# A change to a kernel

A Trainium2 kernel in raw Bass. Each change is traced through the code before it is run; then its result is given, and at the end why.

## The inputs

From the reference program:

~~~python
D_MODEL = 1024
BATCH = 1
SEQ = 256
DEPTH = 2
DEC_BATCH = 1
DEC_SEQ = 512
PAST_LEN = 128
PLE_DIM = 256
HG_WIDTH = D_MODEL // 2
HG_HEADS = 4
HG_DK = HG_WIDTH // HG_HEADS
HG_DV = HG_WIDTH // HG_HEADS
HG_CHUNK = 64
LB_FLOOR = 1e-30
DA_WIDTH = D_MODEL // 2
DA_HEADS = 4
DA_DV = DA_WIDTH // DA_HEADS
DA_DH = DA_DV // 2
Q_BLOCK = 128
D_FF = 2816
CONV_W = 3
ROPE_THETA = 10000.0
EPS = 1e-6
IN_COLS = 5 * HG_WIDTH + 3 * DA_WIDTH + 2 * D_MODEL
kernel_name = "hybrid_hgrn2_diffattn_encoder"
_drawn_inputs = setup_inputs
def setup_inputs(seed: int = 0) -> dict:
    key = jax.random.key(seed)
    ks = jax.random.split(key, 24)
    def nrm(k, shape, s):
        return s * jax.random.normal(k, shape, jnp.float32)
    def gain(k, shape):
        return 1.0 + 0.05 * jax.random.normal(k, shape, jnp.float32)
    return {
        "x_prompt": nrm(ks[0], (BATCH, SEQ, D_MODEL), 1.0),
        "x_sample": nrm(ks[1], (DEC_BATCH, DEC_SEQ, D_MODEL), 1.0),
        "p_prompt": nrm(ks[2], (DEPTH, BATCH, SEQ, PLE_DIM), 1.0),
        "p_sample": nrm(ks[3], (DEPTH, DEC_BATCH, DEC_SEQ, PLE_DIM), 1.0),
        "w_in": nrm(ks[4], (DEPTH, D_MODEL, IN_COLS), D_MODEL ** -0.5),
        "hgrn_lb_logits": nrm(ks[5], (DEPTH, 2, HG_WIDTH), 0.1),
        "hgrn_gnorm": gain(ks[6], (DEPTH, HG_DV)),
        "diff_lambda": nrm(ks[7], (DEPTH, 4, DA_DH), 0.1),
        "diff_subln": gain(ks[8], (DEPTH, DA_DV)),
        "w_branch_a": nrm(ks[9], (DEPTH, HG_WIDTH, D_MODEL), HG_WIDTH ** -0.5),
        "w_branch_b": nrm(ks[10], (DEPTH, DA_WIDTH, D_MODEL), DA_WIDTH ** -0.5),
        "w_out": nrm(ks[11], (DEPTH, D_MODEL, D_MODEL), D_MODEL ** -0.5),
        "norm_mix_pre": gain(ks[12], (DEPTH, D_MODEL)),
        "norm_mix_post": gain(ks[13], (DEPTH, D_MODEL)),
        "w_up": nrm(ks[14], (DEPTH, D_MODEL, 2 * D_FF), D_MODEL ** -0.5),
        "conv_w": nrm(ks[15], (DEPTH, CONV_W, 2 * D_FF), CONV_W ** -0.5),
        "conv_b": nrm(ks[16], (DEPTH, 2 * D_FF), 0.01),
        "w_down": nrm(ks[17], (DEPTH, D_FF, D_MODEL), D_FF ** -0.5),
        "norm_ffn_pre": gain(ks[18], (DEPTH, D_MODEL)),
        "norm_ffn_post": gain(ks[19], (DEPTH, D_MODEL)),
        "w_ple": nrm(ks[20], (DEPTH, PLE_DIM, D_MODEL), PLE_DIM ** -0.5),
        "w_ple_gate": nrm(ks[21], (DEPTH, D_MODEL, D_MODEL), D_MODEL ** -0.5),
        "norm_ple": gain(ks[22], (DEPTH, D_MODEL)),
    }
def setup_inputs(seed=0):
    import zlib
    import numpy as np
    out = dict(_drawn_inputs(seed))
    spreads = {}
    factors = {'hgrn_lb_logits': 21.666, 'conv_b': 5.339}
    for name, (base, spread) in spreads.items():
        noise = np.random.default_rng([zlib.crc32(name.encode()), seed]).standard_normal(out[name].shape)
        drawn = base * np.exp(spread * noise) if base else spread * noise
        out[name] = jnp.asarray(drawn.astype(out[name].dtype))
    for name, factor in factors.items():
        out[name] = (out[name] * factor).astype(out[name].dtype)
    return out
~~~

## The kernel

This version passes the check below. Parts that the changes do not touch are left out, as marked.

~~~python
import math
from contextlib import ExitStack
import concourse.bass as bass
from concourse import mybir
ALU = mybir.AluOpType
ACT = mybir.ActivationFunctionType
F32 = mybir.dt.float32
F32R = mybir.dt.float32r
U8 = mybir.dt.uint8
AX_X = mybir.AxisListType.X
P = 128
DEPTH = 2
TP, TS = 256, 512
T = TP + TS
NT = T // P
D = 1024
KD = D // P
HW = 512
NH = 4
DA_DH = 64
# ... lines 21 to 25 left out
HALVES = ((0, TP), (TP, TS))
# ... lines 27 to 32 left out
SEQ_OF = [(0, TP)] * (TP // P) + [(TP, TS)] * (TS // P)
ISLOTS = 2048
HP, QR = P // 2, P // 4
# ... lines 36 to 47 left out
U_UP = 32
U_DN = 54
N_DN = 42
U_PE = U_DN + N_DN
U_PG = U_PE + 2
N_UNITS = U_PG + 4
HF = NFF // 2
# ... lines 55 to 68 left out
class Steps:
    def __init__(self, sem, names, credit=0):
        self.sem, self.names, self.n, self.credit = sem, list(names), len(names), credit
        self.index = {s: i for i, s in enumerate(self.names)}
        assert len(self.index) == self.n
        self.next = 0
    def step(self, name):
        assert self.names[self.next] == name, (self.names[self.next], name)
        self.next = (self.next + 1) % self.n
        return self.sem, 1
    def at(self, it, name):
        return it * self.n + (self.index[name] + 1 + self.credit)
# ... lines 81 to 125 left out
def product(n):
    q, i = divmod(n, 6)
    return q, 2 * i, 2 if i < 5 else 1
# ... lines 129 to 134 left out
STREAMED = [n for n in range(N_DN) if W_OF[n // 6]]
# ... lines 136 to 145 left out
def gla_names():
    act = ["km0", "dg"] + [f"km{l}" for l in range(1, NL)] + ["x7s", "x7p", "x8f", "x8b"]
# ... lines 148 to 166 left out
def build(nc, x_in, p_in, w_in, lb_logits, gnorm, lam_in, subln, w_a, w_b, w_out, n_mix_pre, n_mix_post,
          w_up, conv_p, w_down, n_ffn_pre, n_ffn_post, w_ple, w_ple_gate, n_ple, ident_in, masks_in,
          rope_in, out):
    with ExitStack() as ctx:
# ... lines 171 to 217 left out
        hT_hi, h_off, _ = put("hT_hi", [P, KD, T], F32R)
        hT_lo, _, h_end = put("hT_lo", [P, KD, T], F32R)
# ... lines 220 to 230 left out
        Qb, KS, QP, F, TOT, AT, AX, vN, gT, FZ, vD, KM0, KM1 = stack(m_off, m_end, [
            ("Qb", [P, T], F32), ("KS", [P, 2, T], F32), ("QP", [P, 2, T], F32), ("F", [P, 2, T], F32),
            ("TOT", [P, 2 * T], F32), ("AT", [P, NT, P], F32), ("AX", [P, len(PAIRS), P], F32),
# ... lines 234 to 237 left out
        O1, ab1 = AX[:, 0:NT, :], view(AX[:], 0, [[1, T]])
# ... lines 239 to 245 left out
        HN = put("HN", [P, KD, T], F32, m_off)[0]
# ... lines 247 to 253 left out
        mT_hi, mT_lo, GT, BT1, BT2 = stack(m_off, m_end, [
            ("mT_hi", [P, KD, T], F32R), ("mT_lo", [P, KD, T], F32R), ("GT", [P, 2, 2, T], F32),
            ("BT1", [P, T], F32), ("BT2", [P, T], F32)])
        Y0w = put("Y0w", [P, NT, 512], F32, m_off + 2 * KD * T * 4)[0]
        TMP = put("TMP", [P, D], F32, m_off + 2 * KD * T * 4 + NT * 512 * 4)[0]
# ... lines 259 to 264 left out
        TW, BW_ = (put(n, [P, HF, 512], F32, h_off + half * 2 * KD * TH * 4)[0] for n, half in (("TW", 1), ("BW", 0)))
        for half in range(2):
            hG.append(stack(h_off + half * 2 * KD * TH * 4, h_end, [(f"hG{half}_hi", [P, KD, TH], F32R), (f"hG{half}_lo", [P, KD, TH], F32R)]))
# ... lines 268 to 275 left out
        GB, AB = (0, 1, 2), (3, 4, 5)
        JK = put("JK", [P, 512], F32, m_end - 2048)[0]
        ps = ctx.enter_context(nc.psum_tensor("ps", [P, 8, 512], F32))
# ... lines 279 to 292 left out
        w_lo = sem("unit_low_part")
# ... lines 294 to 305 left out
        z_out = sem("projection_out_of_psum")
# ... lines 307 to 321 left out
        G_key = steps("gla_keys", ["k0", "k1", "ks", "qp"])
        G_tot = steps("gla_totals", [f"tot{l + 1}" for l in range(NL)])
        G_act, G_dve, G_pe = steps("gla_act", ga), steps("gla_dve", gd), steps("gla_pe", gp)
# ... lines 325 to 332 left out
        ab_act = steps("ab_act", [f"h{c}" for c in range(KD)])
        ab_dve = steps("ab_dve", [f"l{c}" for c in range(KD)])
# ... lines 335 to 405 left out
        def unit(L, j, i=None, each=2):
            n, half = L * N_UNITS + j, L * ((U_DN + N_UNITS - U_PG) // 2) + (j - (U_PG - U_DN if j >= U_PG else 0)) // 2
            turn = (j + L + (j >= U_PG)) % 2
            return (n, half, j % 2, turn) if i is None else (n + i * each, half + i * (each // 2), j % 2, turn)
        def rows(w, L, k0, nk, c0, nc_):
            return w[bass.ds(L, 1), k0 * P:(k0 + nk) * P, bass.ds(c0, nc_)].rearrange("o (k p) n -> p (o k) n", p=P)
        def entry(L, j):
            return L * N_IN + j
# ... lines 414 to 417 left out
        def ph_slot(hi_or_lo, n):
            if n == N_DN - 1:
                return (PZ_hi, PZ_lo)[hi_or_lo][:]
            return (PH_hi, PH_lo)[hi_or_lo][:, n % 2, 0:product(n)[2]]
        def ring_at(L, n):
            return (n + 2 * (L + 1)) % 4 * 1024
        def ring(L, w, n):
            return view(w[:], ring_at(L, n), [[1, product(n)[2] * 512]])
# ... lines 426 to 433 left out
        def sum_operand(name, x, k):
            if name in SUM:
                return SUM[name][x][:, k, :]
            row, half = {"A11": (0, 0), "A12": (4, 0), "S3": (0, 1), "A22": (4, 1)}[name]
            return (hT_hi, hT_lo)[x][:, row + k, half * TH:(half + 1) * TH]
# ... lines 439 to 452 left out
        def w_source(n):
            q, k0, nk = product(n)
            if q in SUM_W:
                return view((BW_ if q in (3, 4) else TW)[:], k0 * 512, [[1, nk * 512]])
            return piece(STREAMED.index(n), nk)
        def a_source(n):
            q, k0, nk = product(n)
            return prod[:, A_OF[q][0], A_OF[q][1], k0:k0 + nk, :]
        def up_out(j, gv, t0, tn):
            return view(ps[:], (4 * (j % 2) + 2 * gv) * 512 + TO + t0, [[1, tn]]) if j < N0 else U[:, j % 2, gv, t0:t0 + tn]
        def gate_tokens(a, k, t):
            return hG[t // HT][a][:, k, t % HT * P:(t % HT + 1) * P]
        def gate_unit(j):
            return IN_UNITS[j][0] is None
        def token_unit(j):
            return not gate_unit(j) and IN_UNITS[j][1] == TOKEN_U
        def stored(L, j):
            return entry(L, j) * 16 + 32
# ... lines 471 to 476 left out
        def _(sp):
# ... lines 478 to 498 left out
            for L in range(DEPTH):
                for j, (h, u) in enumerate(IN_UNITS):
                    if h is None:
                        load(unit(L, j), [rows(w_in, L, 0, KD, 8 * HW + u * 256, 256)])
                    else:
                        load(unit(L, j), [rows(w_in, L, 0, KD, h * P + g * HW, P) for g in GROUPS[u]])
# ... lines 505 to 516 left out
                for j in range(NFF):
                    load(unit(L, U_UP + j), [rows(w_up, L, 0, KD, j * P + half, P) for half in (0, FF)])
                for r in range(PIECES):
                    if r < 4:
                        sp.wait_ge(w_lo, unit(L, U_UP + NFF - 2 + r // 2)[0] + (1 + CREDIT))
                    elif STREAMED[r - 4] // 6 in SUM_W:
# ... lines 523 to 525 left out
                    if r < len(STREAMED):
                        q, k0, nk = product(STREAMED[r])
                        src = rows(w_down, L, W_OF[q][0] * HF + k0, nk, W_OF[q][1] * 512, 512)
# ... lines 529 to 536 left out
        def _(pe):
            mm = nc.tensor.matmul
            pe.wait_ge(id_ld, 16)
            PASSES = ((0, 0), (0, 1), (1, 0))
            hT, mT, PH, PT, W = (hT_hi, hT_lo), (mT_hi, mT_lo), (PH_hi, PH_lo), (PT_hi, PT_lo), (whi, wlo)
            def unit_ready(u):
                pe.wait_ge(w_lo, u[0] + (1 + CREDIT))
            def feature_block(rhs, s, chunks, banks, ready=None):
                n = len(chunks) * 3
                i = 0
                for w0, k in chunks:
                    if ready:
                        ready(k)
                    for a, b in PASSES:
                        for (t0, tn), bank in zip(HALVES, banks):
                            ins = mm(ps[:, bank, 0:tn], W[b][:, s, w0:w0 + P], rhs[a][:, k, t0:t0 + tn],
# ... lines 553 to 555 left out
            def token_chunks(lhs, s, chunks, first, last, counter, names, free, ready):
                for i, (w, k) in enumerate(chunks):
                    ready(k)
                    for t in range(NT):
                        if free and first and i == 0:
                            free(t)
                        for q, (a, b) in enumerate(PASSES):
                            end = last and i == len(chunks) - 1 and q == 2
                            ins = mm(ps[:, t, :], lhs[a][:, k, t * P:(t + 1) * P],
                                     W[b][:, s, w * 512:(w + 1) * 512], start=(first and i == 0 and q == 0), stop=end)
# ... lines 566 to 568 left out
            def turn_sum(L, i):
# ... lines 570 to 573 left out
                elif i in (4, 5):
# ... lines 575 to 581 left out
            def quarter_product(L, j, name):
                a, w, bank = {"P1": ("A11", "B11", 0), "P5": ("S1", "T1", 2), "P6": ("S2", "T2", 0), "P2": ("A12", "B21", 1),
                              "P7": ("S3", "T3", 0), "P3": ("S4", "B22", 2), "P4": ("A22", "N4", 0)}[name]
                opens, ends = name in ("P1", "P5", "P2"), name != "P4"
                for k in range(4):
                    for i, (x, y) in enumerate(PASSES):
                        ins = mm(ps[:, 4 * (j % 2) + bank, 0:TH], quarter(L, W[y], j, (w,))[:, 0, k * P:(k + 1) * P], sum_operand(a, x, k),
# ... lines 589 to 593 left out
            def up_quarters(L, j):
                def low_ready(name):
                    part = next(p for p in q_parts[j] if name in p)
                    pe.wait_ge(q_lo.sem, q_lo.at(L, f"{part}{j}"))
# ... lines 598 to 634 left out
            def up_block(w, b, bank, between):
                for k in range(KD):
                    between(k)
                    for i, (x, y) in enumerate(PASSES):
                        for half in range(2):
                            ins = mm(ps[:, bank + half, (TO, 0)[half]:(TO, 0)[half] + TH], W[y][:, w[3], b * 1024 + k * P:b * 1024 + (k + 1) * P],
                                     hT[x][:, k, half * TH:(half + 1) * TH], start=(k == 0 and i == 0), stop=(k == KD - 1 and i == 2))
# ... lines 642 to 660 left out
            def gla_diagonal(it):
# ... lines 662 to 664 left out
                for c in range(NT):
                    for r in range(4):
                        at, t0 = GB[1] * 512 + 256 + c * P + r * QR, c * P + r * QR
                        ins = mm(tile_rows(r, at, QR), KQ[:, t0:t0 + QR], Qb[:, t0:t0 + QR], start=True, stop=True)
                ins.then_inc(*G_pe.step("diag"))
            def tile_rows(r, at, n):
                return ps[r * n:(r + 1) * n, at // 512, at % 512:at % 512 + n]
            def gla_level(it, l):
                h = LEVELS[l]
                pe.wait_ge(G_act.sem, G_act.at(it, f"km{l}"))
                if l:
                    pe.wait_ge(G_dve.sem, G_dve.at(it, f"uq{l - 1}"))
                else:
                    pe.wait_ge(G_key.sem, G_key.at(it, "qp"))
                    if it:
                        pe.wait_ge(G_out.sem, G_out.at(it - 1, "ab1"))
                for i, c in enumerate((2, 3, 4, 5, 0, 1) if l % 2 else range(NT)):
                    if i == 4:
                        if l:
                            pe.wait_ge(G_dve.sem, G_dve.at(it, f"cp{l - 1}"))
                        else:
                            pe.wait_ge(G_act.sem, G_act.at(it, "dg"))
                    at = GB[1] * 512 + 256 + c * P if l % 2 else GB[0] * 512 + c * P
                    n = HP if h == HP else QR
                    for r in range(P // n):
                        s0, t = c * P + r * n, r ^ 1 if h == n else r
                        queries = QP[:, t % 2, c * P + t * n:c * P + (t + 1) * n] if h == n else \
                            view(QP[:], c * P + t * n, [[2 * h, n // (2 * h)], [T + h, 2], [1, h]])
                        ins = mm(tile_rows(r, at + t * n, n), KM[l % 2][:, s0:s0 + n], queries, start=True, stop=True)
                ins.then_inc(*G_pe.step(f"lv{l}"))
            def gla_near(it):
                pe.wait_ge(G_dve.sem, G_dve.at(it, f"uq{NL - 1}"))
                for i, (s, t) in enumerate(NEAR):
                    d = FW if s < t else BW
                    if i == 4:
                        pe.wait_ge(G_dve.sem, G_dve.at(it, f"cp{NL - 1}"))
                    o = ps[:, GB[2], i * P:(i + 1) * P] if i < 4 else ps[:, GB[1], (i - 2) * P:(i - 1) * P]
                    ins = mm(o, KS[:, d, s * P:(s + 1) * P], QP[:, 1 - d, t * P:(t + 1) * P], start=True, stop=True)
                    if i in (3, 5):
                        ins.then_inc(*G_pe.step("lv7s" if i == 3 else "lv7p"))
            def gla_far(it):
                pe.wait_ge(G_dve.sem, G_dve.at(it, "uq7"))
                for i, (s, t) in enumerate(FAR):
                    if i % 2:
# ... lines 709 to 716 stand in the diff
            def gla_out(it):
                pe.wait_ge(s_v, it * 16 + 16)
                pe.wait_ge(G_act.sem, G_act.at(it, "x8b"))
                for c in range(NT):
                    o = ps[:, GB[c // 4], (c % 4) * P:(c % 4 + 1) * P]
                    others = [(i, s) for i, (s, t) in enumerate(PAIRS) if t == c]
                    mm(o, AT[:, c, :], vN[:, c, :], start=True, stop=False)
                    for n, (i, s) in enumerate(others):
                        ins = mm(o, AX[:, i, :], vN[:, s, :], start=False, stop=(n == len(others) - 1))
                ins.then_inc(*G_pe.step("o"))
            def out_transposes(dve_steps, pe_steps, it, o, banks):
                for c in range(NT):
                    if c in (0, 4):
                        pe.wait_ge(dve_steps.sem, dve_steps.at(it, f"on{3 if c == 0 else 5}"))
                    ins = nc.tensor.transpose(ps[:, banks[c // 4], (c % 4) * P:(c % 4 + 1) * P], o[:, c, :], ident[:])
                    if c in (3, 5):
                        ins.then_inc(*pe_steps.step(f"tro{c // 4}"))
            def att_scores(it, q):
                k0, kn = SEQ_OF[q]
                if q == 0:
                    pe.wait_ge(A_rope.sem, A_rope.at(it, "radd"))
                    if it:
                        pe.wait_ge(A_act.sem, A_act.at(it - 1, "ab1"))
                else:
                    pe.wait_ge(A_act.sem, A_act.at(it, f"e{q - 1}_1"))
                for m in range(2):
                    rows_ = slice(m * DA_DH, (m + 1) * DA_DH)
                    ins = mm(ps[:, AB[m], 0:kn], QK[rows_, 0, q * P:(q + 1) * P], QK[rows_, 1, k0:k0 + kn], start=True, stop=True)
                ins.then_inc(*A_pe.step(f"sc{q}"))
            def att_turn_weights(it, q):
                pe.wait_ge(A_dve.sem, A_dve.at(it, f"al{q}"))
                if q:
                    pe.wait_ge(A_act.sem, A_act.at(it, f"oc{q - 1}"))
                elif it:
                    pe.wait_ge(G_out.sem, G_out.at(it - 1, "ab0"))
                for j in range(SEQ_OF[q][1] // P):
                    ins = nc.tensor.transpose(ps[:, AB[2], j * P:(j + 1) * P], PR[:, q % 2, 0, j * P:(j + 1) * P], ident[:])
                ins.then_inc(*A_pe.step(f"tra{q}"))
            def att_values(it, q):
                k0, kn = SEQ_OF[q]
                pe.wait_ge(A_act.sem, A_act.at(it, f"at{q}"))
                if q == 0:
                    pe.wait_ge(s_vd, it * 16 + 16)
                for j in range(kn // P):
                    ins = mm(ps[:, AB[2], 0:P], At[:, q % 2, j * P:(j + 1) * P], vD[:, k0 // P + j, :],
                             start=(j == 0), stop=(j == kn // P - 1))
                ins.then_inc(*A_pe.step(f"av{q}"))
            def token_tile(w, t, banks):
                o = ps[:, (banks[0][0], banks[0][1], banks[1][0])[t // 2], (t % 2) * 256:(t % 2 + 1) * 256]
                for k in range(KD):
                    for i, (x, y) in enumerate(PASSES):
                        ins = mm(o, hT[x][:, k, t * P:(t + 1) * P], view(W[y][:], w[3] * ISLOTS + k * P, [[1024, 2], [1, P]]),
# ... lines 769 to 775 stand in the diff
                if token:
# ... lines 777 to 788 stand in the diff
                    ins.then_inc(z_last, 1)
            def mixers(L, h):
                it = L * NH + h
# ... lines 792 to 799 stand in the diff
                    att_scores(it, 0)
                    gla_diagonal(it)
                side(PRE)
                for k in range(NL):
                    if k + 1 < NT:
                        att_scores(it, k + 1)
                    gla_level(it, k)
                    if k < NT:
                        att_turn_weights(it, k)
                    side(1 + k)
                    if k < NT:
                        att_values(it, k)
                gla_near(it)
                side(TAIL)
                gla_far(it)
                out_transposes(A_dve, A_pe, it, O2, (AB[0], AB[1]))
                side(TAIL + 1)
                gla_out(it)
                side(TAIL + 2)
                if following:
                    gla_diagonal(it + 1)
                side(TAIL + 3)
                out_transposes(G_out, G_tro, it, O1, (AB[2], GB[0]))
                if following:
                    att_scores(it + 1, 0)
                side(TAIL + 4)
            for L in range(DEPTH):
                def first_tile(t):
                    if t == 0:
                        unit_ready(unit(L, 0))
                    if L:
                        pe.wait_ge(pg_act.sem, pg_act.at(L - 1, f"s1_{t // 2}"))
                    pe.wait_ge(n1["dve"].sem, n1["dve"].at(L, f"lo{t}_1"))
                    token_tile(unit(L, 0), t, ((0, 1), (2, 3)))
                if L == 0:
                    norm_transposes(n1, L, tiles=(0, 1), buffers=hw)
                for t in range(NT):
                    first_tile(t)
                    if t + 2 < NT:
                        norm_transposes(n1, L, tiles=(t + 2,), buffers=hw)
                if L:
                    pe.wait_ge(pg_act.sem, pg_act.at(L - 1, f"s1_{NT - 1}"))
                for u in range(1, DENSE):
                    b0 = 4 * (u % 2)
                    for q in range(4):
                        if u >= 2 and q % 2 == 0:
                            pe.wait_ge(z_out, entry(L, u - 2) * 4 + q + 2)
                        project(unit(L, u), q, token_unit(u), ((b0, b0 + 1), (b0 + 2, b0 + 3)))
                for h in range(NH):
                    mixers(L, h)
                for i in range(2):
                    it = L * 2 + i
                    for u in range(2):
                        w = unit(L, U_BR + u, i)
                        unit_ready(w)
                        for b in range(2):
                            pe.wait_ge(br_dve.sem, br_dve.at(it, f"tb10_{b}") if u else br_dve.before(it, f"tb11_{b}"))
                            split = (lambda k: pe.wait_ge(ab_dve.sem, ab_dve.at(L, f"l{k}"))) if (u, b) == (0, 0) else None
                            feature_block(hT, w[3], [(k * 256 + b * P, k) for k in range(4)], (4 * b, 4 * b + 1), split)
                            ins = feature_block(hT, w[3], [(1024 + k * 256 + b * P, 4 + k) for k in range(4)], (4 * b + 2, 4 * b + 3), split)
# ... lines 860 to 867 left out
                def wo_part(u, t):
# ... lines 869 to 873 left out
                    for k in range(4):
                        for q, (a, b) in enumerate(PASSES):
                            ins = mm(ps[:, t, :], mT[a][:, 4 * u + k, t * P:(t + 1) * P], W[b][:, w[3], k * 512:(k + 1) * 512],
# ... lines 877 to 879 left out
                    elif u:
# ... lines 881 to 889 left out
                def up_part(j, b, th):
                    w, bank = unit(L, U_UP + j), 4 * j + 2 * b + th
# ... lines 892 to 894 left out
                    pe.wait_ge(nr["dve"].sem, nr["dve"].at(L, f"ra{bank}" if bank < 6 else f"lo{NT - 2}_{bank - 6}"))
                    for k in range(KD):
                        for i, (x, y) in enumerate(PASSES):
                            ins = mm(ps[:, bank, (TO, 0)[th]:(TO, 0)[th] + TH], W[y][:, w[3], b * 1024 + k * P:b * 1024 + (k + 1) * P],
                                     hT[x][:, k, th * TH:(th + 1) * TH], start=(k == 0 and i == 0), stop=(k == KD - 1 and i == 2))
# ... lines 900 to 902 left out
                for what, n in ((A, 0), (A, 1), (B, 0), (B, 1), (A, 2), (B, 2), (A, 3), (TURN, 0), (B, 3), (A, 4), (TURN, 1), (A, 5),
# ... lines 904 to 907 left out
                    elif what == UP:
# ... lines 909 to 924 left out
                def part(n, t, k, first, last):
                    q = product(n)[0]
                    for i, (a, b) in enumerate(PASSES):
                        ins = mm(ps[:, FIRST_BANK[q] + t, :], ph_slot(a, n)[:, k, t * P:(t + 1) * P],
                                 view(W[b][:], ring_at(L, n) + k * 512, [[1, 512]]), start=(first and i == 0), stop=(last and i == 2),
                                 skip_group_check=q in ADDS)
                    return ins
                def bank_free(q, t):
# ... lines 933 to 935 left out
                    elif q == 1:
                        pe.wait_ge(q_act.sem, q_act.at(L, f"c21_{NFF - 1}"))
                        pe.wait_ge(q_dve.sem, q_dve.at(L, f"c12_{NFF - 1}"))
                    elif q in (2, 4, 5):
# ... lines 940 to 955 left out
                for n in range(N_DN - 2):
                    q, _, nk = product(n)
                    dn_ready(n)
                    for k in range(nk):
                        for t in range(HT):
# ... lines 961 to 963 left out
                            ins = part(n, t, k, begin and q in OPENS, end)
# ... lines 965 to 971 left out
                for t in range(HT):
                    for n, nk in ((N_DN - 2, 2), (N_DN - 1, 1)):
                        if t == 0:
                            dn_ready(n)
                        for k in range(nk):
                            ins = part(n, t, k, False, n == N_DN - 1)
# ... lines 978 to 992 left out
                def e_tile(i):
# ... lines 994 to 1000 left out
                    for k in range(2):
                        for x, (a, b) in enumerate(PASSES):
                            ins = mm(ps[:, HT + i % HT, :], PT[a][:, k, t * P:(t + 1) * P], ple_ring(L, W[b], c)[:, k * 512:(k + 1) * 512],
                                     start=(k == 0 and x == 0), stop=(k == 1 and x == 2))
                    ins.then_inc(*(pe_pe.step(f"e{i}") if i < 2 * NT - 2 else (w_used, 1)))
                def gate_part(c, u, t):
                    w = unit(L, U_PG + 2 * c + u)
                    if u == 0:
                        if c:
                            pe.wait_ge(pg_act.sem, pg_act.at(L, f"s0_{t}"))
                        elif t < HT:
# ... lines 1012 to 1018 left out
                    for k in range(4):
                        for q, (a, b) in enumerate(PASSES):
                            ins = mm(ps[:, t, :], gate_tokens(a, 4 * u + k, t), W[b][:, w[3], k * 512:(k + 1) * 512],
# ... lines 1022 to 1024 left out
                    elif u:
# ... lines 1026 to 1030 left out
                for c, u, t in ((0, 0, 0), (0, 0, 1), (None, None, 3), (0, 0, 2), (0, 1, 0), (None, None, 4), (0, 1, 1), (0, 1, 2),
# ... lines 1032 to 1037 left out
                    elif c is None:
# ... lines 1039 to 1043 left out
        def _(dve):
# ... lines 1045 to 1088 left out
            def norm_stage(c, it, x, residual=None, bank_ready=None, extra=None):
# ... lines 1090 to 1096 left out
                for s in range(NT + 2):
# ... lines 1098 to 1111 left out
                    if 0 <= n < NT:
                        done(c["pool"], it, f"rs{n}")
                        v.scalar_tensor_tensor(hn_tile(n), x[:, n, :].rearrange("p (k c) -> p k c", k=KD), rsx[:, n:n + 1],
                                               wrows[:, 0, :].rearrange("p (k c) -> p k c", k=KD), ALU.mult, ALU.mult)\
# ... lines 1116 to 1138 left out
            def gla_keys(it):
# ... lines 1140 to 1142 left out
                for d in range(2):
                    c = 6 * it + 3 * d + 2
                    v.tensor_scalar(KS[:, d, :], FZ[:, 1 + d, :], lbtab[:, c:c + 1], None, ALU.mult).then_inc(*G_key.step(f"k{d}"))
                done(G_key, it, "k1")
                v.tensor_tensor(KQ[:], KS[:, 0, :], KS[:, 1, :], ALU.add).then_inc(*G_key.step("ks"))
# ... lines 1148 to 1152 left out
            def level_up_keys(it, l):
                (h, n, halves), (tot, at) = level_halves(l), totals[l]
                done(G_act, it, f"km{l}")
                if l:
                    done(G_tot, it, f"tot{l}")
                v.tensor_tensor(view(KS[:], 0, halves), view(KS[:], 0, halves),
# ... lines 1159 to 1164 left out
            def far_up(it):
# ... lines 1166 to 1169 left out
                v.tensor_tensor(view(KS[:], 2 * P, ends), view(KS[:], 2 * P, ends),
# ... lines 1171 to 1173 left out
            def copy_level(it, l):
                G = G_dve
                if l == 0:
                    done(G_act, it, "dg")
# ... lines 1178 to 1180 left out
                v.copy_predicated(AT[:], view(masks[:], l * P, [[0, NT], [1, P]]),
                                  view(ps[:], GB[1] * 512 + 256 if l % 2 else GB[0] * 512, [[P, NT], [1, P]]))\
                    .then_inc(*G.step(f"cp{l}"))
            def gla_output(it):
                done(G_sq, it, "sq")
                v.tensor_copy(O1[:], view(ps[:], GB[0] * 512, [[P, NT], [1, P]])).then_inc(*G_out.step("o"))
# ... lines 1187 to 1201 left out
            def att_weights(it, q):
# ... lines 1203 to 1206 left out
                elif it:
# ... lines 1208 to 1214 left out
            def mixers(L, h):
# ... lines 1216 to 1258 left out
                for k, n in ((0, 4), (1, 2)):
                    done(G_tro, it, f"tro{k}")
                    cols = slice(4 * k * P, (4 * k + n) * P)
                    v.tensor_tensor((ab1 if following else abT[:, NH - 1, :])[:, cols], ps[:, (AB[2], GB[0])[k], 0:n * P],
# ... lines 1263 to 1266 left out
            for L in range(DEPTH):
# ... lines 1268 to 1289 left out
                for c in range(KD):
                    done(ab_act, L, f"h{c}")
                    v.tensor_tensor(hT_lo[:, c, :], abT[:, c, :], hT_hi[:, c, :].bitcast(F32), ALU.subtract).then_inc(*ab_dve.step(f"l{c}"))
                for i in range(2):
                    it = L * 2 + i
                    for u in range(2):
                        low(unit(L, U_BR + u + 1, i))
                        for b in range(2):
# ... lines 1298 to 1307 left out
                            for k, name, dst in ((0, "ta", BT1), (1, "tb", BT2)):
                                for hf, (t0, tn) in enumerate(HALVES):
                                    v.tensor_tensor(dst[:, t0:t0 + tn], GT[:, b, k, t0:t0 + tn], ps[:, 4 * b + 2 * k + hf, 0:tn], ALU.mult)\
# ... lines 1311 to 1336 left out
                def sum_a(k, i):
                    _, k0, nk = product(i)
                    a11, a21, a12, a22 = (prod[:, f, h, k0:k0 + nk, :] for f, h in ((0, 0), (0, 1), (1, 0), (1, 1)))
                    if k == "S2":
                        done(s1_dve, L, f"s{HF + k0 + nk - 1}")
# ... lines 1342 to 1348 left out
                def sum_w(n):
                    q, k0, nk = product(n)
                    tw, bw = (view(x[:], k0 * 512, [[1, nk * 512]]) for x in (TW, BW_))
# ... lines 1352 to 1367 left out
                def sides(j, gv):
                    C, u, nm = (CG, CV)[gv], j % 2, "gv"[gv]
                    done(up_act, L, f"c{nm}{j}")
                    for side, w0 in (("l", 0), ("r", 2)):
                        for hf, (t0, tn) in enumerate(HALVES):
                            if side == "l":
                                at, src = C[:, u, t0 + 1:t0 + tn], up_out(j, gv, t0, tn - 1)
                            else:
                                at, src = C[:, u, t0:t0 + tn - 1], up_out(j, gv, t0 + 1, tn - 1)
                                done(up_dve, L, f"{nm}{hf}l{j}")
                            v.scalar_tensor_tensor(at, src, conv_all[:, j, 4 * gv + w0:4 * gv + w0 + 1], at, ALU.mult, ALU.add)\
# ... lines 1379 to 1407 left out
                def weight_sum(j, name):
                    n, half, s, _ = unit(L, U_UP + j)
                    if name == "T1":
                        dve.wait_ge(w_loaded[s], half * 32 + 32)
                    elif name == "T2":
# ... lines 1413 to 1420 left out
                def quarter_low(j, *names):
                    part = "".join(names)
                    if part == "T3N4":
                        dve.wait_ge(w_hi, unit(L, U_UP + j)[0] + 1)
                    else:
                        done(q_hi, L, f"{part}{j}")
                    v.tensor_tensor(quarter(L, wlo, j, names), raw_quarter(j, names), quarter(L, whi, j, names).bitcast(F32), ALU.subtract)\
                        .then_inc(*((w_lo, 1) if part == "T3N4" else q_lo.step(f"{part}{j}")))
                def quarter_sum(j, name):
                    u, bank = j % 2, 4 * (j % 2)
                    if name == "c11":
                        done(q_pe, L, f"P2{j}")
                        done(q_act, L, f"p1_{j}")
                        v.tensor_tensor(U[:, u, 0, 0:TH], ps[:, bank + 1, 0:TH], U[:, u, 0, 0:TH], ALU.add).then_inc(*q_dve.step(f"c11_{j}"))
                    elif name == "c22":
                        done(q_act, L, f"u3_{j}")
                        v.tensor_tensor(U[:, u, 1, TH:T], U[:, u, 1, TH:T], P5c[:], ALU.add).then_inc(*q_dve.step(f"c22_{j}"))
                    else:
                        done(q_pe, L, f"P3{j}")
                        done(q_act, L, f"u2_{j}")
                        v.tensor_tensor(U[:, u, 1, 0:TH], ps[:, bank + 2, 0:TH], U[:, u, 1, 0:TH], ALU.add).then_inc(*q_dve.step(f"c12_{j}"))
# ... lines 1442 to 1689 left out
        def _(act):
# ... lines 1691 to 1693 left out
            def high(u, free=None):
                n, half, s, g = u
                act.wait_ge(w_loaded[s], half * 32 + 32)
                act.wait_ge(w_used, free[0] + (1 + CREDIT) if free else n + 1)
                a(whi[:, g, :], raw[:, s, :], ACT.Copy).then_inc(w_hi, 1)
            def used(u):
                act.wait_ge(w_used, u[0] + (1 + CREDIT))
            def norm_stage(c, it, x, junk, residual=None, extra=None, x_ready=None):
                def split(h):
                    for k in range(2):
                        done(c["pe"], it, f"tr{h}_{k}")
                        a(hT_hi[:, 4 * k:4 * k + 4, h * P:(h + 1) * P], ps[:, turn_bank(h, k), :].rearrange("p (k t) -> p k t", k=4), ACT.Copy)\
                            .then_inc(*c["act"].step(f"hi{h}_{k}"))
                for s in range(NT + 2):
# ... lines 1708 to 1715 left out
                    if 0 <= n < NT:
# ... lines 1717 to 1722 left out
                        a(junk(n), x[:, n, :].rearrange("p (k c) -> p k c", k=KD), ACT.Square, accum_out=ssx[:, n:n + 1]).then_inc(*c["act"].step(f"sqx{n}"))
# ... lines 1724 to 1748 left out
            def merge_keys(it, l):
# ... lines 1750 to 1754 left out
                a(KM[l % 2][:], view(KS[:], 0, [[2 * h, T // (2 * h)], [T + h, 2], [1, h]]), ACT.Copy).then_inc(*G_act.step(f"km{l}"))
            def gla_diagonal(it):
# ... lines 1757 to 1759 left out
                a(AT[:], view(ps[:], GB[1] * 512 + 256, [[P, NT], [1, P]]), ACT.Copy).then_inc(*G_act.step("dg"))
            def att_exponentials(it, n):
# ... lines 1762 to 1765 left out
                elif it:
# ... lines 1767 to 1770 left out
            def copy_out(L, j, b, banks):
                e = entry(L, j)
# ... lines 1773 to 1777 left out
                if token_unit(j):
                    places = ((banks[0], 0, 512), (banks[1], 0, 512)) if b == 0 else ((banks[0], 0, 256), (banks[0], 256, 256))
                else:
                    places = ((banks[0], 0, TP), (banks[1], 0, TS))
                at = 0
                for bank, c0, cn in places:
                    a(gst[b][:, at:at + cn], ps[:, bank, c0:c0 + cn], ACT.Copy).then_inc(z_out, 1)
                    at += cn
            def store_out(L, j, b):
                h, u = IN_UNITS[j]
                act.wait_ge(z_out, entry(L, j) * 4 + (2 * b + 2))
                if token_unit(j):
# ... lines 1790 to 1807 left out
            def load_qk(L, h):
# ... lines 1809 to 1815 left out
                half = DA_DH // 2
                for n in range(4):
                    act.dma_start(QKs[n * half:(n + 1) * half], src[(n ^ 1) * half:((n ^ 1) + 1) * half]).then_inc(s_qk, 16)
# ... lines 1819 to 1831 left out
            def heads_high(L, c):
                if c == NH - 1:
                    done(G_out, L * NH + NH - 1, "ab1")
                if c == KD - 1:
                    done(A_act, L * NH + NH - 1, "ab1")
                a(hT_hi[:, c, :], abT[:, c, :], ACT.Copy).then_inc(*ab_act.step(f"h{c}"))
            def mixers(L, h):
# ... lines 1839 to 1849 left out
                if h == 0:
                    att_exponentials(it, 0)
                    gla_diagonal(it)
                side(PRE)
                for k in range(NL):
                    side_out(1 + k)
                    if k:
                        if k == 1:
                            act.wait_ge(ab_st[1], heads_stored(L, h))
                        done(A_pe, it, f"av{k - 1}")
                        a(O2[:, k - 1, :], ps[:, AB[2], 0:P], ACT.Identity, scale=rc[:, (k - 1) % 2, 0:1]).then_inc(*A_act.step(f"oc{k - 1}"))
                    if k + 1 < NL:
                        merge_keys(it, k + 1)
                    side_store(1 + k)
                    if k + 1 < NT:
                        att_exponentials(it, k + 1)
                    if k < NT:
                        kn = SEQ_OF[k][1]
                        done(A_pe, it, f"tra{k}")
                        if k == 0 and it:
                            done(A_dve, it - 1, "ss")
                        a(At[:, k % 2, 0:kn], ps[:, AB[2], 0:kn], ACT.Copy).then_inc(*A_act.step(f"at{k}"))
                    side(1 + k)
                    if following and k == 2:
                        load_qf(L, h + 1)
                    if following and k == 5:
                        load_qk(L, h + 1)
                    if following and k == 6:
                        gla_silu(it + 1)
                done(A_act, it, f"oc{NT - 1}")
                a(SQ2, O2[:], ACT.Square).then_inc(*A_act.step("sq"))
                if following:
                    gla_sigmoids(it + 1)
                side_out(TAIL)
                act.wait_ge(ab_st[0], heads_stored(L, h))
                done(G_pe, it, "lv7s")
                a(AX[:, 0:4, :], ps[:, GB[2], :].rearrange("p (i t) -> p i t", t=P), ACT.Copy).then_inc(*G_act.step("x7s"))
                done(G_pe, it, "lv7p")
                a(AX[:, 4:6, :], ps[:, GB[1], 256:512].rearrange("p (i t) -> p i t", t=P), ACT.Copy).then_inc(*G_act.step("x7p"))
                side_store(TAIL)
                side(TAIL)
# ... lines 1891 to 1897 stand in the diff
                    a((ab2 if following else abT[:, 2 * NH - 1, :])[:, 4 * k * P:(4 * k + n) * P], ps[:, AB[k], 0:n * P], ACT.Copy).then_inc(*A_act.step(f"ab{k}"))
                if following:
                    done(A_act, it, "ab1")
                    act.dma_start(abD[(NH + h) * P:(NH + h + 1) * P, :], ab2).then_inc(ab_st[1], 16)
                else:
                    done(A_dve, it, "ss")
                    for b in range(2):
                        act.wait_ge(ab_st[b], heads_stored(L, h))
                    load_ab(0, NH - 1)
                    load_ab(NH, NH - 1)
                side(TAIL + 1)
                side_out(TAIL + 2)
                if following:
                    merge_keys(it + 1, 0)
                side_store(TAIL + 2)
                done(G_pe, it, "o")
                a(SQ1[:], view(ps[:], GB[0] * 512, [[P, NT], [1, P]]), ACT.Square).then_inc(*G_sq.step("sq"))
                side(TAIL + 2)
                side_out(TAIL + 3)
                if following:
                    gla_diagonal(it + 1)
                side_store(TAIL + 3)
                if following:
                    load_v(L, h + 1)
                else:
                    unit_stored(L, N_IN - NH)
                    done(A_pe, it, f"av{NT - 1}")
                    done(G_pe, it, f"lv{NL - 1}")
                    for b in range(2):
                        load_gates(L, b)
                side(TAIL + 3)
                side_out(TAIL + 4)
                if following:
                    att_exponentials(it + 1, 0)
                side_store(TAIL + 4)
                if following:
                    done(G_out, it, "ab1")
                    act.dma_start(abD[h * P:(h + 1) * P, :], ab1).then_inc(ab_st[0], 16)
                side(TAIL + 4)
                if following:
                    for j, b in side_halves(h + 1, PRE):
                        copy_out(L, j, b, (6, 7))
                        store_out(L, j, b)
                else:
                    act.wait_ge(s_ab, L * 32 + 32)
                    act.wait_ge(z_last, L + 1)
                    for c in range(KD // 2):
# ... lines 1945 to 1955 left out
            def first_high(L, h):
                for k in range(2):
                    done(n1["pe"], L, f"tr{h}_{k}")
                    a(hT_hi[:, 4 * k:4 * k + 4, h * P:(h + 1) * P], ps[:, 6 + k, :].rearrange("p (k t) -> p k t", k=4), ACT.Copy)\
# ... lines 1960 to 1966 left out
            for L in range(DEPTH):
# ... lines 1968 to 2003 left out
                for c in range(KD // 2, KD):
# ... lines 2005 to 2008 left out
                for i in range(2):
                    it = L * 2 + i
                    for u in range(2):
# ... lines 2012 to 2016 left out
                        for b in range(2):
# ... lines 2018 to 2020 left out
                            a(mT_hi[:, bass.ds(i * 4 + (2 * u + b), 1), :].rearrange("p o t -> p (o t)"), BT1[:], ACT.Copy)\
                                .then_inc(*br_act.step(f"mh{u}_{b}"))
                done(ab_dve, L, f"l{KD - 1}")
# ... lines 2024 to 2056 left out
                def high_dn(n):
                    if product(n)[0] in SUM_W:
# ... lines 2059 to 2063 left out
                    elif n == 2:
# ... lines 2065 to 2067 left out
                    a(ring(L, whi, n), w_source(n), ACT.Copy).then_inc(w_hi, 1)
                def prod_high(n):
                    q, k0, nk = product(n)
                    if q == 3:
                        done(s1_dve, L, f"s{HF + k0 + nk - 1}")
                    elif q in A_SUM:
                        done(dn_dve, L, f"{A_SUM[q]}_{n % 6}")
                    else:
                        done(up_dve, L, f"pr{HF * A_OF[q][0] + k0 + nk - 1}")
                        if q == 0 and k0 < N0:
                            act.wait_ge(s_rl[0], L * 32 + 32)
                        if q == 1:
                            act.wait_ge(s_rl[1], L * 16 + 16)
                            if k0 + nk > HF - 2:
# ... lines 2082 to 2086 left out
                    elif n >= 2:
                        used(unit(L, U_DN + n - 2))
                    a(ph_slot(0, n), a_source(n), ACT.Copy).then_inc(*dn_act.step(f"ph{n}"))
                def center(j, gv):
# ... lines 2091 to 2097 left out
                    elif gv == 0:
# ... lines 2099 to 2114 left out
                def load_products(i, f, h, k0, nk):
                    for n in range(2):
                        if nk > n:
                            act.wait_ge(*product_stored(L, f * HF + k0 + nk - 1 - n))
                    src = pD[(f * HF + k0) * P:(f * HF + k0 + nk) * P, h * TH:(h + 1) * TH].rearrange("(k p) t -> p k t", p=P)
                    act.dma_start(prod[:, f, h, k0:k0 + nk, :], src).then_inc(s_rl[i], 16)
                def sum_high(i):
# ... lines 2122 to 2125 left out
                    a(sum_home(name, 0, t), ps[:, TURN_BANK[i], :].rearrange("p (k t) -> p k t", k=4), ACT.Copy).then_inc(*row_act.step(f"{name}_{t}"))
                def quarter_high(j, *names):
                    part = "".join(names)
                    _, half, s, _ = unit(L, U_UP + j)
                    if names[0] in ("B11", "B22"):
                        act.wait_ge(w_loaded[s], half * 32 + 32)
                    else:
                        done(w_sum, L, f"{names[-1]}{j}")
                    if part == "T3N4" and j > N0:
                        used(unit(L, U_UP + j - 1))
                    elif part == "B22":
# ... lines 2137 to 2140 left out
                    elif j > N0:
                        done(q_pe, L, f"{'P6' if part == 'T1T2' else 'P2'}{j - 1}")
                    else:
                        used(unit(L, U_UP + (N0 - 1 if part == "T3N4" else N0 - 2)))
                    a(quarter(L, whi, j, names), raw_quarter(j, names), ACT.Copy)\
                        .then_inc(*((w_hi, 1) if part == "T3N4" else q_hi.step(f"{part}{j}")))
                def quarter_copy(j, name):
                    u, bank = j % 2, 4 * (j % 2)
# ... lines 2149 to 2157 left out
                    a(dst, ps[:, bank + (2 if name == "p5" else 0), 0:TH], ACT.Copy).then_inc(*q_act.step(f"{name}_{j}"))
# ... lines 2159 to 2224 left out
                def residual(s, between=None):
# ... lines 2226 to 2236 left out
                    if h >= 0:
                        if h in (0, HT):
                            act.wait_ge(w_lo, unit(L, U_DN + (29 if h == 0 else N_DN - 1))[0] + (1 + CREDIT))
                        for k in range(2):
                            done(f2["pe"], L, f"tr{h}_{k}")
                            a(hG[h // HT][0][:, 4 * k:4 * k + 4, h % HT * P:(h % HT + 1) * P],
                              ps[:, 6 + k, :].rearrange("p (k t) -> p k t", k=4), ACT.Copy).then_inc(*f2["act"].step(f"hi{h}_{k}"))
# ... lines 2244 to 2250 left out
                def turned(b):
# ... lines 2252 to 2254 left out
                    a(view(PT_hi[:], b * 512, [[1, 512]]), ps[:, 6 + b % 2, :], ACT.Copy).then_inc(*pt_act.step(f"h{b}"))
                squared = None
                for n in range(N_DN):
# ... lines 2258 to 2269 left out
                    if n < 3:
                        i = n
                        k0, nk = 4 * i, min(4, HF - 4 * i)
                        for c, dst in ((1, BW_), (0, TW)):
                            act.dma_start(dst[:, k0:k0 + nk, :], rows(w_down, L, k0, nk, c * 512, 512)).then_inc(bw_ld[i], 16)
                    for q, k, t in copies_act(n):
                        if q is not None:
# ... lines 2277 to 2280 left out
                            a({"s1": Y11, "s5": Y22, "s2": Y12}[k][:, t, :], ps[:, FIRST_BANK[q] + t, :], ACT.Copy).then_inc(*dn_act.step(f"{k}_{t}"))
                            continue
# ... lines 2283 to 2305 left out
                    if n in (38, 39):
# ... lines 2307 to 2309 left out
                        a(ple_ring(L, whi, n - 38), piece(r), ACT.Copy).then_inc(w_hi, 1)
# ... lines 2311 to 2313 left out
                def e_out(i):
# ... lines 2315 to 2319 left out
                    a(E[c][:, t, :], ps[:, HT + i % HT, :], ACT.Copy).then_inc(*pe_act.step(f"e{i}"))
# ... lines 2321 to 2377 left out
def kernel(**inputs):
# ... lines 2379 to 2401 left out
    for l, h in enumerate(LEVELS):
# ... lines 2403 to 2422 left out
~~~

## The check

Each version is built for the chip and then run in the instruction-level simulator with its race detector on. The run must end, and the outputs must be finite and agree with the reference within bounds. A version can fail by a data race, a semaphore race, a deadlock, NaN or inf, wrong values, a read of memory that it has not written, or a refusal by the build. The simulator fills memory that was never written with NaN and refuses most reads of bytes that still belong to an earlier tile.

## Change 1, to the kernel above

~~~diff
--- before.py
+++ after.py
@@ -709,8 +709,8 @@
                         continue
                     d = FW if s < t else BW
                     if i == 4:
-                        pe.wait_ge(G_act.sem, G_act.at(it, "x7p"))
-                    ins = mm(ps[:, GB[i // 4], (i % 4) * P:(i % 4 + 2) * P], KS[:, d, s * P:(s + 1) * P],
+                        pe.wait_ge(G_act.sem, G_act.at(it, "x7s"))
+                    ins = mm(ps[:, GB[i // 4 * 2], (i % 4) * P:(i % 4 + 2) * P], KS[:, d, s * P:(s + 1) * P],
                              QP[:, 1 - d, t * P:(t + 2) * P], start=True, stop=True)
                     if i in (2, 6):
                         ins.then_inc(*G_pe.step("lv8f" if i == 2 else "lv8b"))
@@ -769,7 +769,7 @@
                                  start=(k == 0 and i == 0), stop=(k == KD - 1 and i == 2))
                 if t in (3, 5):
                     ins.then_inc(z_mid if t == 3 else w_used, 1)
-            def project(w, q, token, banks, gate=False):
+            def project(w, q, token, banks, gate=False, second_bank=None):
                 if q == 0:
                     unit_ready(w)
                 b, half = divmod(q, 2)
@@ -777,12 +777,24 @@
                     for t in ((0, 1), (2, 3), (4,), (5,))[q]:
                         token_tile(w, t, banks)
                     return
-                for k in range(4 * half, 4 * half + 4):
-                    for i, (x, y) in enumerate(PASSES):
-                        for (t0, tn), bank in zip(HALVES, banks[b]):
-                            w0 = k * 256 + b * P if gate else b * 1024 + k * P
-                            ins = mm(ps[:, bank, 0:tn], W[y][:, w[3], w0:w0 + P],
-                                     hT[x][:, k, t0:t0 + tn], start=(k == 0 and i == 0), stop=(k == KD - 1 and i == 2))
+                def product(k, i, part):
+                    (x, y), (t0, tn), bank = PASSES[i], HALVES[part], banks[b][part]
+                    w0 = k * 256 + b * P if gate else b * 1024 + k * P
+                    return mm(ps[:, bank, 0:tn], W[y][:, w[3], w0:w0 + P],
+                              hT[x][:, k, t0:t0 + tn], start=(k == 0 and i == 0), stop=(k == KD - 1 and i == 2))
+                k0 = 4 * half
+                if second_bank:
+                    for part in range(2):
+                        if part:
+                            second_bank()
+                        for k in range(2):
+                            for i in range(3):
+                                product(k, i, part)
+                    k0 = 2
+                for k in range(k0, 4 * half + 4):
+                    for i in range(3):
+                        for part in range(2):
+                            ins = product(k, i, part)
                 if half:
                     ins.then_inc(z_mid if b == 0 else w_used, 1)
                 elif gate and b and w[0] % N_UNITS == N_IN - 1:
@@ -792,8 +804,13 @@
                 following = h + 1 < NH
                 def side(s):
                     for j, q in side_quarters(h, s):
-                        if q % 2 == 0:
-                            pe.wait_ge(z_out, entry(L, j) * 4 + (1 if token_unit(j) and q else q))
+                        e = entry(L, j) * 4 + q
+                        if q % 2 == 0 and token_unit(j):
+                            pe.wait_ge(z_out, e - 1 if q else e)
+                        elif q % 2 == 0:
+                            pe.wait_ge(z_out, e - 1)
+                            project(unit(L, j), q, False, ((6, 7), (6, 7)), gate_unit(j), lambda: pe.wait_ge(z_out, e))
+                            continue
                         project(unit(L, j), q, token_unit(j), ((6, 7), (6, 7)), gate_unit(j))
                 if h == 0:
                     pe.wait_ge(z_out, entry(L, DENSE) * 4 - 2)
@@ -1891,7 +1908,7 @@
                 side_out(TAIL + 1)
                 for k, b in enumerate("fb"):
                     done(G_pe, it, f"lv8{b}")
-                    a(AX[:, 6 + 4 * k:10 + 4 * k, :], ps[:, GB[k], :].rearrange("p (i t) -> p i t", t=P), ACT.Copy).then_inc(*G_act.step(f"x8{b}"))
+                    a(AX[:, 6 + 4 * k:10 + 4 * k, :], ps[:, GB[2 * k], :].rearrange("p (i t) -> p i t", t=P), ACT.Copy).then_inc(*G_act.step(f"x8{b}"))
                 side_store(TAIL + 1)
                 for k, n in ((0, 4), (1, 2)):
                     done(A_pe, it, f"tro{k}")
~~~

### Trace

**Step 1. The diff, hunk by hunk.**
- `gla_far`: the second group of far products (i = 4, 6) moves from bank `GB[1]` to `GB[i // 4 * 2]`. Its wait changes from `x7p` to `x7s`.
- `project` signature: new argument `second_bank=None`.
- `project` body: the matmul moves into a local `product(k, i, part)`. With `second_bank`, chunks k = 0, 1 run bank by bank, and the callback runs before the second bank.
- `mixers.side` on PE: the `z_out` thresholds are rewritten. Non-token units now start at `e - 1` and wait for `e` before their second bank.
- ACT `x8f`/`x8b`: the source becomes `GB[2 * k]`, so banks 0 and 2.

**Step 2. Far products: indices.** `GB = (0, 1, 2)`. The trips i = 0, 2 write bank 0 at columns 0:256 and 256:512. The trips i = 4, 6 give `GB[2]`, bank 2, same columns. ACT reads `ps[:, GB[2 * k], :]`, bank 0 for "f" and bank 2 for "b", into `AX[6:10]` and `AX[10:14]`. Writer and reader agree, and the steps `lv8f` (i = 2) and `lv8b` (i = 6) still follow the last write of each bank.

**Step 3. Is bank 2 free when i = 4 writes it?** Its last writer was `gla_near` i = 0..3, read by `x7s` through `ps[:, GB[2], :]`. The new wait names exactly `x7s`. Bank 0 was last read by `cp6` (with NL = 7), and `gla_near` waits for `cp{NL - 1}` at i = 4, earlier on the same PE queue. Both banks are closed.

**Step 4. Who writes bank 2 after `x8b` reads it?** `gla_diagonal(it + 1)` writes from column `1*512 + 256` for 768 columns: bank 1's upper half and all of bank 2. On PE it comes after `gla_out(it)`, which waits `G_act.at(it, "x8b")`. That count also includes `x7p` and `x8f`, so `gla_out` may write banks 0 and 1. The dropped `x7p` wait therefore leaves no gap. `x7s` is an earlier ACT step than `x7p`, so no cycle appears.

**Step 5. The local name `product`.** It shadows the module function `product(n)` only inside `project`. `part` lies outside, so it still reaches the module's function.

**Step 6. Loops of `project`.** `second_bank` is passed only for even q, so half = 0. Part 0 runs k = 0, 1 with i = 0..2, then the callback, then part 1 does the same; afterwards k = 2, 3 runs both parts. Each bank gets `start` once, at k = 0, i = 0, in its own zero region. Each bank keeps its old order of sums. The last `ins` is k = 3, i = 2, part 1, so the `elif gate and b ...` branch still has the final matmul to increment from, and PE matmuls complete in order. Without the callback, `k0 = 4 * half` gives the old loop. The lambda's `e` is used before the loop moves on.

**Step 7. `z_out` values for token units.** With e = entry·4 + q, q = 0 waits e as before. q = 2 waits e − 1 = entry·4 + 1, equal to the old `entry*4 + 1`. These are unchanged.

**Step 8. Non-token, q = 2.** The unit's own half b = 0 is copied as `(banks[0], 0, TP), (banks[1], 0, TS)`: bank 6 makes entry·4 + 1, bank 7 makes entry·4 + 2. The new first wait is entry·4 + 1, then entry·4 + 2 before bank 7. Each wait matches its bank.

**Step 9. Non-token, q = 0.** Here e = entry·4, and the first wait is entry·4 − 1: all but the last copy of the preceding unit. Does that leave bank 6 free? If the preceding unit is non-token, its b = 1 copies are bank 6 then bank 7, so the missing copy is on bank 7 and bank 6 is free.

If the preceding unit is a token unit, `copy_out` takes `((banks[0], 0, 256), (banks[0], 256, 256))` for b = 1. Both copies are on bank 6. At entry·4 − 1 only columns 0:256 have been copied, and the copy of bank 6 columns 256:512 is still to come or running. The first trip then writes `ps[:, 6, 0:256]`. The new test looks at `token_unit(j)` alone, never at unit j − 1. The old wait of entry·4 covered both copies.

**Step 10. Is this a conflict, with disjoint columns?** The Trainium skill's PSUM page states that a TensorE write and a ScalarE read in one bank and quadrant at once raise `PSUM_COLLISION`, even on disjoint columns. The kernel works to the same granularity: odd levels do bank 2's tiles first and wait for `cp{l - 1}` before bank 1's upper half, although that copy reads only bank 1's lower half.

**Step 11. Does a side unit that is non-token follow a token unit?** `IN_UNITS` and `side_quarters` are left out. The last unit is a gate unit (`gate and b and w[0] % N_UNITS == N_IN - 1`), and the side code handles token units, so some side token unit is followed by a non-token one.

**Step 12. Could another wait order it?** At sides 2 to 6, `att_turn_weights(k)` waits `oc{k-1}`, which ACT issues after `side_out(1 + k)`; copies issued there would be ordered. From `side(7)` onward no such wait precedes: `gla_level(6)` waits `km6`, issued before `side_out(7)`, and at TAIL + 1 PE has waited only for `x7s`, issued before `side_out(TAIL + 1)`. ACT takes `load_qf` at k = 2, `load_qk` at k = 5 and `load_v` only at TAIL + 3, which suggests that the token unit comes late in each head, where only `z_out` orders the copy. The exact slot is not printed.

**Step 13. Weighing.** The far-bank move holds, closed by `x7s` and by `gla_out`'s `x8b`. The loop split holds too. The weak place is `pe.wait_ge(z_out, e - 1)` after a token unit: PE would open bank 6 while ACT still reads its upper half, with nothing printed to order them. The likeliest outcome is a data race report on PSUM bank 6; a pass remains possible if the hidden schedule puts every such boundary behind an `oc` wait.

Verdict before the run: it fails with a data race (chance of passing: 34 in 100).

### Result

The version failed with a data race.

~~~text
PsumBankConflict: PSUM bank conflict (core 0): PE WRITE(ps) and the earlier Activation READ(ps) both use PSUM bank 6, partitions 0-31, and nothing orders them: the earlier instruction is Activation instruction #132 and engine PE is only synchronized with Activation instructions through #131.
Prior Instruction I-23045 : ACT Activation out=[dt.float32@gst1_77_set+256:[[768, 128], [1, 256]]] in=[dt.float32@ps_set+3328:[[4096, 128], [1, 256]], 0, 1, 0] func=ActivationFunctionType.Copy  update:S[projection_out_of_psum]++1
Current Instruction I-1992 :  PE Matmult wait:S[unit_low_part]>=11 out=[dt.float32@ps_set+3072:[[4096, 128], [1, 256]]] in=[dt.float32r@hT_hi_83_set:[[6144, 128], [1, 256]], dt.float32r@whi_80_set:[[4096, 128], [1, 128]]] start_tensor_calc=True stop_tensor_calc=False tile_size=(128, 128) tile_position=(0, 0) 
~~~

## Trying a fix

Step 9 found it: Activation #132 reads `ps` at 3328, bank 6 column 256, into `gst1+256`, while the Matmult opens 3072, bank 6; PE is ordered only through #131. After a token unit, the first wait must count both copies.

~~~diff
--- before.py
+++ after.py
@@ -809,5 +809,5 @@
                             pe.wait_ge(z_out, e - 1 if q else e)
                         elif q % 2 == 0:
-                            pe.wait_ge(z_out, e - 1)
+                            pe.wait_ge(z_out, e if q == 0 and token_unit(j - 1) else e - 1)
                             project(unit(L, j), q, False, ((6, 7), (6, 7)), gate_unit(j), lambda: pe.wait_ge(z_out, e))
                             continue
~~~

With q = 0 after a token unit, PE waits for `entry(L, j) * 4`, the value made by the last copy of bank 6. Elsewhere the missing copy is on bank 7, guarded by the callback. The full threshold is the one the original kernel used, so it adds no deadlock. The remaining risk is a second fault in left-out lines, such as the first side unit's banks or the far products in bank 2; the printed waits cover both. Chance of passing: 88 in 100.

The patched version passed the check.

The run confirms that `z_out` at e after a token unit orders the pair; the patched version was not run on a chip. This cures the fault. It gives up the early start only at that boundary, where the callback's wait on e is then already met. The move of the far products passed with the rest but was not tested alone. For the first side unit, that the missing copy is on bank 7 and that the printed waits cover its banks are guesses: `DENSE` and `IN_UNITS` are left out.

## Why change 1 failed

What decides is that PSUM is guarded by bank and quadrant, so a count of copies frees a bank only when it includes every copy that reads it. Before the change the side unit waited for `entry(L, j) * 4`, which counted all of the preceding unit's copies, whatever their banks.

A chip can be harmed: the Trainium skill's PSUM page says that colliding reads mostly return wrong data. No chip run is shown.

The trace in hindsight. The forecast was right. Step 9 decided it by naming both the boundary and the pair that the run then reported, and step 10 supplied the bank-level rule.

Step 11 (that a non-token unit follows a token unit among the side units) and step 12 (which slot it falls in) rested on `IN_UNITS` and `side_quarters`, which are left out; step 12's reading of the `load_qf` and `load_v` places is a guess. The failing run and the pass of the patched version settle that such a boundary exists and that at least one is not covered by another wait. They do not name the unit or the slot.

To carry over. When a semaphore wait is loosened by one count because the last increment is taken to belong to another PSUM bank, list which bank each counted copy reads for every kind of preceding unit, and treat accesses by two engines to disjoint columns of one bank in the same quadrant as a conflict unless some wait orders them.
